# A change to a kernel

A Trainium2 kernel in raw Bass. Each change is traced through the code before it is run; then its result is given, and at the end why.

## The inputs

From the reference program:

~~~python
D_MODEL = 1024
BATCH = 1
SEQ = 256
DEPTH = 2
SSD_EXPAND = 2
SSD_D_INNER = SSD_EXPAND * D_MODEL
SSD_HEAD_DIM = 64
SSD_N_HEADS = SSD_D_INNER // SSD_HEAD_DIM
SSD_N_GROUPS = 4
SSD_HEADS_PER_GROUP = SSD_N_HEADS // SSD_N_GROUPS
SSD_D_STATE = 128
SSD_CONV_WIDTH = 4
SSD_CHUNK = 128
SSD_CONV_DIM = SSD_D_INNER + 2 * SSD_N_GROUPS * SSD_D_STATE
S5_WIDTH = D_MODEL
S5_GROUP = 16
S5_N_GROUPS = S5_WIDTH // S5_GROUP
S5_STATE = 64
S5_MIN_STEP = 0.001
S5_MAX_STEP = 0.1
S5_MAX_REAL = -1e-4
FFN_HIDDEN = 2816
RMS_EPS = 1e-6
IN_PROJ_DIM = SSD_D_INNER + SSD_CONV_DIM + SSD_N_HEADS + S5_WIDTH + 2 * D_MODEL
SPLITS = list(np.cumsum([SSD_D_INNER, SSD_CONV_DIM, SSD_N_HEADS, S5_WIDTH, D_MODEL]))
HEAD_DIM = 64
MIX_HEADS = 12
MIX_WIDTH = MIX_HEADS * HEAD_DIM
MEM_HEADS = 4
MEM_WIDTH = MEM_HEADS * HEAD_DIM
MEM_LEN = 256
CONV_WIDTH = 3
ROPE_DIM = HEAD_DIM // 4
ROPE_THETA = 500000.0
MOBA_BLOCK = 256
MOBA_TOPK = 3
MOBA_Q_CHUNK = 16
D_FF = 2816
N_EXPERTS = 8
def setup_inputs(seed=0):
    out = dict(first_inputs(seed))
    for name, value in second_inputs(seed + 1).items():
        if name != "x":
            out[name + "_2"] = value
    return out
def setup_inputs(seed=0):
    import zlib
    import numpy as np
    out = dict(_drawn_inputs(seed))
    spreads = {}
    factors = {'s5_lambda_re': 200.0,
     'ffn2_post_g': 2.894,
     's5_lambda_im': 22.128,
     's5_b_re': 32.28,
     's5_b_im': 29.122,
     's5_c_re': 30.408,
     's5_c_im': 27.168,
     's5_log_step': 24.528}
    for name, (base, spread) in spreads.items():
        noise = np.random.default_rng([zlib.crc32(name.encode()), seed]).standard_normal(out[name].shape)
        drawn = base * np.exp(spread * noise) if base else spread * noise
        out[name] = jnp.asarray(drawn.astype(out[name].dtype))
    for name, factor in factors.items():
        out[name] = (out[name] * factor).astype(out[name].dtype)
    return out
~~~

## The kernel

This version passes the check below. Parts that the changes do not touch are left out, as marked.

~~~python
from collections import defaultdict
from contextlib import ExitStack, contextmanager
import numpy as np
import concourse.bass as bass
from concourse import mybir
F32 = mybir.dt.float32
F32R = mybir.dt.float32r
BF16 = mybir.dt.bfloat16
I32 = mybir.dt.int32
ALU = mybir.AluOpType
ACT = mybir.ActivationFunctionType
AX_X = mybir.AxisListType.X
MULT, ADD, SUB, MIN, MAX, EQ = ALU.mult, ALU.add, ALU.subtract, ALU.min, ALU.max, ALU.is_equal
P = 128
T = 256
D = 1024
DT = D // P
DEPTH = 2
HID = 2816
STEPS = HID // 256
# ... lines 21 to 26 left out
RING = 3
# ... lines 28 to 49 left out
B_MEM, B_INA = 0, 4
B_WO1 = B_INA + 10
B_FFN = B_WO1 + 4
B_KV = B_FFN + 3 * STEPS
B_Q = B_KV + 6
B_WO2 = B_Q + 4
# ... lines 56 to 92 left out
    put("first", (N_EXPERTS - np.arange(N_EXPERTS))[None, :])
    return c
def causal_mask():
# ... lines 96 to 102 stand in the diff
        "sum_added": 2, "picked": 1, "y_copied": 1, "scatter_ready": 1, "down_used": 11, "gathered": 1,
        "front_used": 11, "back_used": 11, "hidden_turned": 11, "scatter_turned": 1, "scattered": 1, "raw_a":
        128, "raw_b": 64, "raw_c": 128, "front_in_1": 128, "back_in_1": 128, "front_in_2": 96, "back_in_2": 96,
        "down_in_1": 64, "down_in_2": 48, "hi_ready": 33, "xh_ready": 2, "moe_silu": 11, "kh_ready": 11,
        "dve_step": 1},
    "pass": {
        "front_ready": 88, "back_ready": 88, "down_ready": 88, "x_ready": 16, "staged": 88, "hidden_ready": 88,
        "sum_added": 16, "picked": 9, "y_copied": 8, "scatter_ready": 8, "down_used": 88, "gathered": 8,
        "front_used": 88, "back_used": 88, "hidden_turned": 88, "scatter_turned": 8, "scattered": 8, "raw_a":
        1024, "raw_b": 512, "raw_c": 1024, "front_in_1": 1024, "back_in_1": 1024, "front_in_2": 768,
# ... lines 113 to 119 stand in the diff
        "group_sq": 4, "acc_read": 2, "chunk_used": 123, "prm_psum": 1, "turned": 12, "gate_a": 22, "up_a": 22,
        "s5_psum": 1, "c_psum": 8, "in_psum": 8, "local_psum": 8, "e_psum": 8, "y5_psum": 8, "dtok_psum": 1,
        "gm_psum": 4, "cum_psum": 16, "xt_psum": 8, "y_psum": 16, "group_sum": 4},
    "moe_step": {
        "staged": 1, "front_ready": 1, "back_ready": 1, "down_ready": 1, "hidden_ready": 1, "down_used": 1,
# ... lines 125 to 138 left out
    def due(self, name, n=1):
        self.seen[name] += n
        return self._value(self.seen, name)
    def one(self, name):
        self.given[name] += 1
        return 1
# ... lines 145 to 148 left out
    def last(self, name):
        return self._value(self.given, name)
    @contextmanager
    def loop(self, eng, n, where):
        before = [dict(k) for k in (self.seen, self.given)]
# ... lines 154 to 177 left out
def build(nc, a, out):
    ctx = ExitStack()
    with ctx:
# ... lines 181 to 185 left out
        H = sb("H", [P, 2, D])
# ... lines 187 to 194 left out
        G = sb("G", [P, 16, T])
        conv_in = sb("conv_in", [P, 2, 2, T + 3])
        conv_out = sb("conv_out", [P, 2, 2, T])
        gain = conv_out[:, :, :, :].rearrange("p a b n -> p (a b n)")
# ... lines 199 to 208 left out
        eps = sb("eps", [P, 5])
        sums = sb("sums", [P, 3, 2])
        zero_bf = sb("zero_bf", [1, P], BF16)
        PS = ctx.enter_context(nc.psum_tensor("PS", [P, 8, 512], F32))
# ... lines 213 to 226 left out
        weighted, scaled, unused = by_token(U5[:, :, :]), by_token(G[:, 0:8, :]), by_token(G[:, 8:16, :])
        weighted_2, unused_2 = wk(0, 2, D), wk(4096, 2, D)
        BY_TOKEN, OUT_BY_TOKEN = (PS[:, b:b + 4, :].rearrange("p (t b) n -> p t (b n)", t=2) for b in (0, 4))
# ... lines 230 to 270 left out
        ins = flat(XC[:, 8:12, :]).rearrange("p (w n) -> p w n", w=8)
# ... lines 272 to 285 left out
        gmask = wk(3072, 2, 384)
        xt = wk(3840, 2, 2 * T)
# ... lines 288 to 294 stand in the diff
                 "gm_psum gm_ready xt_psum xt_ready cum_psum decay_ready masked y_psum y_ready "
                 "group_sq group_sum group_root group_ready acc_read glu_ready "
# ... lines 297 to 300 left out
                 "act_step dve_step pool_step pool_waited sp_waited out_sent").split()
        s = {n: ctx.enter_context(nc.semaphore(n)) for n in names}
        LANDED = ("raw_a", "raw_b", "raw_c")
# ... lines 304 to 314 left out
        def _(sp):
            n = Count()
            def load(slot, src, cols=2048, alone=False):
                sp.wait_ge(s["weights_ready"], n.due("weights_ready"))
                if alone:
                    sp.sem_inc(s["sp_waited"], 1)
                sp.dma_start(raw[:, slot, 0:cols].rearrange("p (k n) -> p k n", k=src.shape[1]), src)\
# ... lines 322 to 326 left out
            def load_gain(row):
                sp.dma_start(gain, row.to_broadcast([P, D])).then_inc(s["gain_in"], 16)
            def load_shift(row):
                sp.dma_start(shift, row.to_broadcast([P, D])).then_inc(s["gain_in"], 16)
# ... lines 331 to 341 left out
            def load_gains(l):
                row = 0
                for name in ("ffn1_pre_g", "ffn1_post_g", "mix_pre_g", "mix_post_g", "ffn2_pre_g", "ffn2_post_g",
                             "ssd_norm_g", "s5_d", "ssd_conv_b"):
                    src = a[name][l].rearrange("(k p) -> k p", p=P)
                    sp.dma_start(prm_rows[row:row + src.shape[0], 0, :], src).then_inc(s["gains_in"], 16)
                    row += src.shape[0]
                sp.dma_start(prm_rows[0:96, 1, :], a["ssd_conv_w"][l].rearrange("w (k p) -> (w k) p", p=P))\
                  .then_inc(s["gains_in"], 16)
# ... lines 351 to 367 left out
            sp.dma_start(H[:, :, :], a["x"][0].rearrange("(t p) d -> p t d", p=P)).then_inc(s["x_in"], 16)
            sp.dma_start(con[:, :], a["consts"]).then_inc(s["consts_in"], 16)
            load_gains(0)
            for l in range(DEPTH):
                ffn1 = a["ffn1_w_gate"][l], a["ffn1_w_up"][l], a["ffn1_w_down"][l]
                ffn_step(*ffn1, 0)
                sp.wait_ge(s["h_ready"], n.due("h_ready", 2))
# ... lines 375 to 388 left out
                for kind, i in GLU_ORDER:
                    src = chunk_r(a["w_branch_b"][l], 256 * i) if kind == "b" else \
# ... lines 391 to 402 left out
                sp.wait_ge(s["h_ready"], n.due("h_ready", 2))
# ... lines 404 to 431 left out
            sp.wait_ge(s["h_ready"], n.due("h_ready", 2))
# ... lines 433 to 436 left out
            for i in range(6):
                if i == 3:
                    sp.wait_ge(s["h_ready"], n.due("h_ready", 2))
# ... lines 440 to 471 left out
            for kind in ("front", "back"):
                sp.wait_ge(s["weights_ready"], n.due("weights_ready"))
                load_half(kind, 0, 0, MOE_RAW[kind][0], MOE_LANDED[kind][0])
            sp.wait_ge(s["weights_ready"], n.due("weights_ready"))
# ... lines 476 to 478 left out
            sp.wait_ge(s["h_ready"], n.due("h_ready", 2))
# ... lines 480 to 494 left out
            for t in range(2):
                sp.wait_ge(s["h_ready"], n.due("h_ready"))
                sp.dma_start(out[0][t * P:(t + 1) * P, :], H[:, t, :]).then_inc(s["out_sent"], 16)
            sp.wait_ge(s["out_sent"], n.due("out_sent", 32))
        @block.tensor
        def _(pe):
# ... lines 501 to 503 left out
            def warm(bank, count):
                for _ in range(count):
                    mm(PS[:, bank, 0:256], cst("ident"), con[:, 0:256], start=True, stop=True, skip_group_check=True)
# ... lines 507 to 510 left out
            def col_tile(dst, slot, u, width=256, tokens=T, fresh=False):
                for k in range(DT):
                    if fresh and k % 2 == 0:
                        pe.wait_ge(s["x_ready"], n.due("x_ready"))
                    last = product(dst, slot, x_hi[:, k, 0:tokens], x_lo[:, k, 0:tokens], k * width + u * P, k == 0)
                return last
            def c_chunk(c, tiles=2, width=256, fresh=False):
# ... lines 518 to 522 left out
                pe.wait_ge(s["weights_ready"], n.due("weights_ready"))
                for u in range(tiles):
                    last = col_tile(PS[:, bank, u * T:(u + 1) * T], c % RING, u, width, fresh=fresh and u == 0)
                last.then_inc(s["chunk_used"], n.one("chunk_used"))
# ... lines 527 to 531 left out
            def r_tile(slot, kt, k):
                for o in range(DT):
                    last = product(ACC[:, o, :], slot, k_hi[:, k, :], k_lo[:, k, :], kt * D + o * P, False)
                return last
            def r_chunk(c, i):
                pe.wait_ge(s["weights_ready"], n.due("weights_ready"))
                for kt in range(2):
                    pe.wait_ge(s["staged"], n.due("staged"))
                    last = r_tile(c % RING, kt, (2 * i + kt) % 4)
                last.then_inc(s["chunk_used"], n.one("chunk_used"))
            def token_chunk(c, i, bank=0):
                slot = c % RING
                pe.wait_ge(s["weights_ready"], n.due("weights_ready"))
                for kt in range(2):
                    pe.wait_ge(s["staged"], n.due("staged"))
                    for t in range(2):
                        hi, lo = (x[:, (2 * i + kt) % 4, t * P:(t + 1) * P] for x in (k_hi, k_lo))
                        for left, right in ((hi, w_hi), (hi, w_lo), (lo, w_hi)):
# ... lines 550 to 555 stand in the diff
                    pe.wait_ge(s[event], n.due(event))
                    for k in range(DT):
                        last = nc.tensor.transpose(ACC[:, k, t * P:(t + 1) * P], src[:, t, k * P:(k + 1) * P], cst("ident"))
                        if t and k % 2:
                            last.then_inc(s["turned"], n.one("turned"))
# ... lines 561 to 564 left out
            def sum_features(src, bank, tiles=DT):
                for k in range(tiles):
                    last = mm(PS[:, bank, 0:T], cst("ones"), src[:, k, :], start=(k == 0), stop=(k == tiles - 1))
                return last
            def turn_row(dst, src):
                return mm(dst, src, cst("ident", 32, 0, 32), start=True, stop=True, skip_group_check=True)
# ... lines 571 to 576 left out
            def ffn(rows=False):
                def step(first=False, turned=False):
                    pe.wait_ge(s["weights_ready"], n.due("weights_ready"))
                    col_tile(PS[:, 4, 0:T], 0, 0, fresh=first).then_inc(s["gate_a"], n.one("gate_a"))
                    if first:
                        zero_acc()
                    pe.wait_ge(s["weights_ready"], n.due("weights_ready"))
                    col_tile(PS[:, 5, 0:T], 1, 0).then_inc(s["up_a"], n.one("up_a"))
                    col_tile(PS[:, 6, 0:T], 0, 1).then_inc(s["chunk_used"], n.one("chunk_used"))
                    if turned:
                        pe.wait_ge(s["s5c_ready"], n.due("s5c_ready"))
                    col_tile(PS[:, 7, 0:T], 1, 1).then_inc(s["chunk_used"], n.one("chunk_used"))
# ... lines 589 to 687 left out
            def mixer():
# ... lines 689 to 718 left out
                pe.wait_ge(s["x_ready"], n.due("x_ready", 2))
# ... lines 720 to 729 left out
                warm(6, 10)
# ... lines 731 to 733 left out
            pe.sem_inc(s["chunk_used"], RING)
            n.given["chunk_used"] += RING
            n.due("weights_ready", RING)
            pe.wait_ge(s["consts_in"], 16)
            pe.wait_ge(s["setup_done"], n.due("setup_done"))
            with n.loop(pe, DEPTH, "layer"):
                pe.wait_ge(s["gains_in"], n.due("gains_in", 16 * 10))
                for i in range(2):
                    last = nc.tensor.transpose(PS[:, 7, 96 * i:96 * i + 96], prm_rows[0:96, i, :], cst("ident", 96, 0, 96))
                last.then_inc(s["prm_psum"], n.one("prm_psum"))
# ... lines 744 to 753 stand in the diff
                for k in range(DT):
                    hi, lo = (x[:, k, t * P:(t + 1) * P] for x in (x_hi, x_lo))
                    whi, wlo = (x[:, slot, k * 256:(k + 1) * 256] for x in (w_hi, w_lo))
# ... lines 757 to 760 left out
            def v_chunk(c):
# ... lines 762 to 766 left out
                pe.wait_ge(s["weights_ready"], n.due("weights_ready"))
                for t in range(2):
                    last = row_tile(PS[:, bank, t * T:(t + 1) * T], c % RING, t)
                last.then_inc(s["chunk_used"], n.one("chunk_used"))
            def turn_tokens(src):
                for k in range(DT):
                    for t in range(2):
                        last = nc.tensor.transpose(PS[:, 4 + k // 2, (k % 2) * T + t * P:(k % 2) * T + (t + 1) * P],
                                                   src[:, t, k * P:(k + 1) * P], cst("ident"))
                    if k % 2:
                        last.then_inc(s["turned"], n.one("turned"))
            def attention(heads, wait):
# ... lines 779 to 808 left out
                for p in range(pairs):
# ... lines 810 to 813 left out
                    if p == 0:
                        warm(6, wait)
# ... lines 816 to 819 left out
            n.due("h_ready", 6 * DEPTH)
            pe.wait_ge(s["mem_in"], n.due("mem_in", 16))
            turn_tokens(x_tok)
            for l in range(2):
                c_chunk(B_MEM + 2 * l, fresh=(l == 0))
                if l:
                    pe.wait_ge(s["h_ready"], n.peek("h_ready", 2))
                    pe.wait_ge(s["params2_in"], n.due("params2_in", 16 * 4))
                    nc.tensor.transpose(PS[:, 7, 0:ROWS2], prm_rows[0:ROWS2, 0, :], cst("ident", ROWS2, 0, ROWS2))\
                      .then_inc(s["prm_psum"], n.one("prm_psum"))
                    turn_stream(H, "h_ready")
# ... lines 831 to 834 left out
            pe.wait_ge(s["prm_ready"], n.due("prm_ready"))
            attention(heads_a, 15)
# ... lines 837 to 846 stand in the diff
                for t in tiles:
                    if swaps[0] >= 2:
# ... lines 849 to 859 left out
            warm(0, 8)
            swap(rope_at[10])
            pe.wait_ge(s["roped"], n.due("roped", 2))
            attention(heads_b, 5)
# ... lines 864 to 870 stand in the diff
                for k in (2 * b, 2 * b + 1):
                    for t in range(2):
# ... lines 873 to 875 left out
            warm(6, 4)
# ... lines 877 to 884 left out
            warm(6, 3)
            pe.wait_ge(s["routed"], n.due("routed"))
            passes = pe.value_load(n_pass[0:1, :].bitcast(I32), min_val=1, max_val=2)
            def gather(turned=True):
                if not turned:
                    pe.wait_ge(s["picked"], n.due("picked"))
                for k in range(DT):
                    for t in range(2):
                        last = mm(PS[:, 2 + k // 4, (k % 4) * P:(k % 4 + 1) * P], H[:, t, k * P:(k + 1) * P],
# ... lines 894 to 905 left out
            def half(kind, k0):
# ... lines 907 to 925 left out
            def down():
                d_ = MOE_SLOT["down"]
                pe.wait_ge(s["down_ready"], n.due("down_ready"))
                pe.wait_ge(s["staged"], n.due("staged"))
# ... lines 930 to 964 left out
            pe.wait_ge(s["weights_ready"], n.due("weights_ready", 2))
            with n.loop(pe, passes, "pass"):
# ... lines 967 to 970 left out
                pe.wait_ge(s["x_ready"], n.due("x_ready", 2))
# ... lines 972 to 974 left out
                with n.loop(pe, N_EXPERTS - 1, "expert"):
                    with n.loop(pe, STEPS - 3, "moe_step"):
                        step()
                    step(turns=True, gathers=True)
                    pe.wait_ge(s["x_ready"], n.due("x_ready", 2))
                    step()
                    step(scatters=True)
                with n.loop(pe, STEPS - 3, "moe_step"):
# ... lines 983 to 985 left out
                warm(3, 8)
# ... lines 987 to 989 left out
        def _(act):
            n = Count()
            fn = nc.scalar.activation
            pos = [-1]
            run = [0]
            def convert(slot, transfers=1):
                act.wait_ge(s[LANDED[slot]], n.due(LANDED[slot], 16 * transfers))
                act.wait_ge(s["chunk_used"], n.due("chunk_used"))
                pos[0] += 1
                fn(w_hi[:, slot, :], raw[:, slot, :], ACT.Copy).then_inc(s["hi_ready"], n.one("hi_ready"))
            def wait_used(c):
# ... lines 1001 to 1022 stand in the diff
                    act.wait_ge(s["turned"], n.due("turned"))
                    for k in (2 * b, 2 * b + 1):
                        last = fn(x_hi[:, k, :], ACC[:, k, :], ACT.Copy, scale=prm[:, g0 + k:g0 + k + 1])
# ... lines 1026 to 1038 stand in the diff
                    fn(act_out[:, 0, :], PS[:, 4, 0:T], ACT.Silu).then_inc(s["silu_done"], n.one("silu_done"))
                    wait_used(pos[0] + 1)
                    fn(act_out[:, 1, :], PS[:, 6, 0:T], ACT.Silu).then_inc(s["silu_done"], n.one("silu_done"))
                    for slot in range(slots):
                        convert(slot)
                    n.due("staged", 2)
                done = 0
                for j in sorted({*parts, STEPS - 2}):
                    with n.loop(act, j + 1 - done, "step"):
                        step(RING)
                    pos[0] += RING * (j - done)
# ... lines 1050 to 1053 left out
            def evict(dst, func):
                wait_used(pos[0] + 1)
# ... lines 1056 to 1062 left out
            def s5_angles():
                act.wait_ge(s["s5_step"], n.due("s5_step"))
                fn(s5row[:, 9, :], s5row[:, 8, :], ACT.Sin)
                fn(s5row[:, 10, :], s5row[:, 8, :], ACT.Abs).then_inc(s["act_step"], n.one("act_step"))
                act.wait_ge(s["act_step"], n.last("act_step"))
                fn(s5row[:, 10, :], s5row[:, 10, :], ACT.Sin, scale=-1.0, bias=eps[0:32, 1:2])\
                    .then_inc(s["s5_exp"], n.one("s5_exp"))
            def s5_tables():
                act.wait_ge(s["turns_ready"], n.due("turns_ready"))
                x, size, _ = turns
                fn(size, x, ACT.Abs).then_inc(s["act_step"], n.one("act_step"))
# ... lines 1074 to 1076 left out
                act.wait_ge(s["act_step"], n.last("act_step"))
# ... lines 1078 to 1087 left out
            def s5_inputs(t):
                act.wait_ge(s["in_psum"], n.due("in_psum"))
                view = lambda x: x.rearrange("p (w g n) -> p w g n", w=8, g=2)
                src, dst = view(PS[:, 0:2, :].rearrange("p b n -> p (b n)")), view(ins.rearrange("p w n -> p (w n)"))
# ... lines 1092 to 1114 left out
            def last_tap(i):
                wait_used(pos[0] + 1)
                if i not in CONV_ORDER[:2]:
                    act.wait_ge(s["silu_conv"], n.last("silu_conv"))
                for u in range(2):
                    t = 2 * i + u
                    fn(conv_out[:, i % 2, u, :], PS[:, 4 + run[0] % 2, u * T:(u + 1) * T], ACT.Identity,
                       scale=prm[:, 168 + t:169 + t], bias=prm[:, 72 + t:73 + t])
# ... lines 1123 to 1132 left out
            def ssd_decay(i):
# ... lines 1134 to 1137 left out
                for h in range(4):
# ... lines 1139 to 1144 left out
                    fn(d[:, T:T + P], row[:, P:T], ACT.Relu, scale=-1.0, bias=dt_tok[:, 3, hd:hd + 1])\
                        .then_inc(s["act_step"], n.one("act_step"))
                    act.wait_ge(s["act_step"], n.last("act_step"))
                    dd = d.rearrange("p (a n) -> p a n", n=P)[:, 0:3:2, :]
                    fn(dd, dd, ACT.Exp, scale=-1.0).then_inc(s["decay_ready"], n.one("decay_ready"))
# ... lines 1150 to 1153 left out
            def mixer():
                run[0] = 0
                for k, (kind, i) in enumerate(TICKS):
# ... lines 1157 to 1171 left out
                    if kind == "u":
                        wait_used(pos[0] + 1)
# ... lines 1174 to 1176 left out
                    if kind == "d":
                        wait_used(pos[0] + 1)
# ... lines 1179 to 1186 left out
                    if kind == "z":
                        if i < 2:
                            act.wait_ge(s["silu_conv"], n.last("silu_conv"))
                        wait_used(pos[0] + 1)
# ... lines 1191 to 1201 left out
                for g in range(GROUPS):
# ... lines 1203 to 1205 left out
                    fn(group_squares[g % 2], XC[:, 4 * g:4 * g + 4, :], ACT.Square)\
# ... lines 1207 to 1210 left out
                for i in range(2):
                    fn(x_hi[:, 4 * i:4 * i + 4, :], U5[:, 4 * i:4 * i + 4, :], ACT.Copy)\
                        .then_inc(s["xh_ready"], n.one("xh_ready"))
                for i in range(8):
                    convert((C_A + i) % RING)
                n.due("staged", 16)
                run[0] = 0
                for k, (kind, i) in enumerate(GLU_ORDER):
                    if kind == "v":
                        if i >= 2:
                            act.wait_ge(s["staged"], n.due("staged", 2))
# ... lines 1222 to 1225 left out
                n.due("staged", 4)
                for i in range(3):
                    convert((C_OUT + i) % RING)
                n.due("staged", 8)
            act.wait_ge(s["setup_done"], n.due("setup_done"))
            near_root()
            for l in range(DEPTH):
                pre_norm(0, (2,) if l else (0, 1, 2))
                pos[0] = -1
                ffn({3: (s5_exps,), 4: (s5_angles,), 6: (s5_tables,)})
# ... lines 1236 to 1242 stand in the diff
            run[0] = 0
            def split_stream(bank=0):
                for b in range(4):
                    act.wait_ge(s["turned"], n.due("turned"))
                    fn(flat(x_hi[:, 2 * b:2 * b + 2, :]), PS[:, bank + b, :], ACT.Copy)\
                        .then_inc(s["xh_ready"], n.one("xh_ready"))
            def layer_norm(split=True, late=None):
# ... lines 1250 to 1257 stand in the diff
                    convert(late)
            def attention(heads):
                pairs = len(heads) // 2
                for p in range(pairs + 2):
                    if p < pairs:
                        b = p % 2
                        act.wait_ge(s["att_max"], n.due("att_max"))
                        for u in range(2):
                            for t in range(2):
                                src = probs[:, b, u, t, :] if heads[2 * p][5] else PS[:, 2 * b + u, t * T:(t + 1) * T]
                                i = 2 * u + t
                                last = fn(probs[:, b, u, t, :], src, ACT.Exp, scale=ATTN_SCALE,
                                          bias=att_small[:, b, 4 + i:5 + i], accum_out=att_small[:, b, 8 + i:9 + i])
# ... lines 1271 to 1284 left out
            pos[0] = -1
            act.wait_ge(s["rope_ang"], n.due("rope_ang"))
            fn(rope_sin, rope_a, ACT.Sin)
            fn(rope_b, rope_a, ACT.Abs).then_inc(s["act_step"], n.one("act_step"))
            act.wait_ge(s["act_step"], n.last("act_step"))
            fn(rope_cos, rope_b, ACT.Sin, scale=-1.0, bias=eps[:, 1:2]).then_inc(s["rope_table"], n.one("rope_table"))
            for l in range(2):
                for i in range(2):
                    evict(G[:, 4 * i + 2 * l:4 * i + 2 * l + 2, :], ACT.Copy)
                    if l == 1 and i == 1:
                        act.wait_ge(s["prm_psum"], n.due("prm_psum"))
                        fn(prm[:, 0:ROWS2], PS[:, 7, 0:ROWS2], ACT.Copy).then_inc(s["prm_ready"], n.one("prm_ready"))
# ... lines 1297 to 1321 left out
            for b in range(4):
                act.wait_ge(s["turned"], n.due("turned"))
                fn(flat(squares[:, 2 * b:2 * b + 2, :]), PS[:, b, :], ACT.Copy).then_inc(s["logit_ready"], n.one("logit_ready"))
# ... lines 1325 to 1329 left out
            def expert_inputs():
                act.wait_ge(s["gathered"], n.due("gathered"))
                for i in range(2):
                    fn(x_hi[:, 4 * i:4 * i + 4, 0:P], PS[:, 2 + i, :].rearrange("p (k n) -> p k n", n=P), ACT.Copy)\
                        .then_inc(s["xh_ready"], n.one("xh_ready"))
# ... lines 1335 to 1365 left out
            act.wait_ge(s["chunk_used"], n.due("chunk_used"))
            with n.loop(act, passes, "pass"):
# ... lines 1368 to 1373 left out
                with n.loop(act, N_EXPERTS - 1, "expert"):
                    for j in range(2, STEPS - 1):
                        step(j)
                    step(STEPS - 1, inputs=True, turns=True)
                    step(0, copies=True)
                    step(1)
                for j in range(2, STEPS - 1):
                    step(j)
                step(STEPS - 1, turns=True)
                hidden_high()
                y_copy()
            layer_norm(split=False)
        @block.vector
        def _(dve):
            n = Count()
            v = nc.vector
            tt, ts, stt = v.tensor_tensor, v.tensor_scalar, v.scalar_tensor_tensor
            pos = [-1]
            def then(ins):
                ins.then_inc(s["dve_step"], n.one("dve_step"))
                dve.wait_ge(s["dve_step"], n.last("dve_step"))
            def convert(slot):
                dve.wait_ge(s["hi_ready"], n.due("hi_ready"))
                tt(w_lo[:, slot, :], raw[:, slot, :], w_hi[:, slot, :].bitcast(F32), SUB)\
                    .then_inc(s["weights_ready"], n.one("weights_ready"))
                n.due("chunk_used")
                pos[0] += 1
            def wait_used(c):
                dve.wait_ge(s["chunk_used"], n.peek("chunk_used", c - pos[0]))
            def low_parts(src):
                for i in range(2):
# ... lines 1405 to 1416 stand in the diff
                    convert(slots[0])
                if g0 == 0:
                    dve.wait_ge(s["prm_ready"], n.due("prm_ready"))
                for b in range(4):
                    dve.wait_ge(s["xh_ready"], n.due("xh_ready"))
                    for k in (2 * b, 2 * b + 1):
                        ins = stt(x_lo[:, k, :], ACC[:, k, :], prm[:, g0 + k:g0 + k + 1], x_hi[:, k, :].bitcast(F32), MULT, SUB)
# ... lines 1424 to 1437 stand in the diff
                make(k_hi[:, k, 0:tokens])
                then(make(stage[:, k % 2, 0:tokens]))
                tt(k_lo[:, k, 0:tokens], stage[:, k % 2, 0:tokens], k_hi[:, k, 0:tokens].bitcast(F32), SUB)\
                    .then_inc(s["staged"], n.one("staged"))
            def ffn(parts={}):
                def step(slots):
                    for u in range(2):
                        dve.wait_ge(s["silu_done"], n.due("silu_done"))
                        if u == 0:
                            dve.wait_ge(s["up_a"], n.due("up_a"))
                        else:
                            wait_used(pos[0] + 2)
# ... lines 1450 to 1453 left out
                for j in sorted({*parts, STEPS - 2}):
                    with n.loop(dve, j + 1 - done, "step"):
                        step(RING)
                    pos[0] += RING * (j - done)
# ... lines 1458 to 1557 left out
            def s5_projections():
                re, im = power[:, 0], power[:, 1]
                turned = lambda x: x.rearrange("p k q -> p q k")
# ... lines 1561 to 1675 left out
            def ssd_outputs(i):
                dve.wait_ge(s["c_evicted"], n.due("c_evicted"))
                for u in range(2):
# ... lines 1679 to 1681 left out
                    stt(XC[:, t, :], XC[:, t, :], 0.5, zbuf[i % 3][:, u, :], MULT, MULT).then_inc(s["y_ready"], n.one("y_ready"))
# ... lines 1683 to 1692 left out
            def split_inputs(src, c0, count=4, prepare=None):
                for i in range(5):
                    if i < 4:
# ... lines 1696 to 1699 left out
                        for u in range(2):
                            t = 2 * i + u
                            then(v.tensor_copy(k_hi[:, t % 4, :], src[:, t, :]))
                            tt(k_lo[:, t % 4, :], src[:, t, :], k_hi[:, t % 4, :].bitcast(F32), SUB)\
                                .then_inc(s["staged"], n.one("staged"))
# ... lines 1705 to 1775 left out
            v.memset(eps[:, 0:1], RMS_EPS)
            v.memset(eps[:, 1:2], HALF_PI)
            v.memset(eps[:, 2:3], LN_EPS)
            v.memset(eps[:, 3:4], 4 * RMS_EPS)
            v.memset(conv_in[:, :, :, :], 0.0)
            v.memset(zero_bf[:, :], 0.0).then_inc(s["setup_done"], n.one("setup_done"))
            dve.sem_inc(s["weights_ready"], RING)
            n.given["weights_ready"] += RING
            dve.wait_ge(s["x_in"], 16)
            dve.sem_inc(s["h_ready"], 2)
            n.given["h_ready"] += 2
            for l in range(DEPTH):
                pre_norm(0, (2,) if l else (0, 1, 2))
                pos[0] = -1
                tables_at = lambda *tiles: tuple((lambda t=t: s5_table(t)) for t in tiles)
                ffn({2: (s5_rows_a,), 3: (s5_rows_b,), 4: (s5_rows_c,), 5: (s5_columns, s5_turns), 6: (s5_powers,),
                     7: (s5_projections,), 8: (lambda: s5_bvecs(0), *tables_at(0)), 9: (*tables_at(1, 2, 3), lambda: v.memset(local, 0.0))})
# ... lines 1793 to 1799 stand in the diff
            def then_on(ins, event):
                ins.then_inc(s[event], n.one(event))
                dve.wait_ge(s[event], n.last(event))
            def split_stream(bank=0):
                for b in range(4):
# ... lines 1805 to 1820 stand in the diff
                    split_stream()
                if late is not None:
                    convert(late)
            def attention(heads):
                pairs = len(heads) // 2
                for p in range(pairs + 1):
# ... lines 1827 to 1838 left out
                    if p:
                        b = (p - 1) % 2
                        dve.wait_ge(s["att_exp"], n.due("att_exp"))
                        then(v.reciprocal(att_small[:, b, 0:4], att_small[:, b, 8:12]))
# ... lines 1843 to 1857 left out
            then(stt(rope_a, rope_b, -TWO_PI_HI, rope_a, MULT, ADD))
            then(stt(rope_a, rope_b, -TWO_PI_LO, rope_a, MULT, ADD))
# ... lines 1860 to 1865 left out
            dve.wait_ge(s["prm_ready"], n.due("prm_ready"))
            n.due("c_evicted", 4 + 6)
            for i in range(10):
                if i >= 7:
# ... lines 1870 to 1873 left out
                    for w in range(3):
                        for t in (2 * i - 14, 2 * i - 13):
# ... lines 1876 to 1878 left out
                            else:
                                ins = stt(tapped[:, t, :], gated[:, t, w:w + T], tap, tapped[:, t, :], MULT, ADD)
# ... lines 1881 to 1883 left out
                convert((B_INA + i) % RING)
            then(ins)
# ... lines 1886 to 1896 stand in the diff
                for t in tiles:
                    dve.wait_ge(s["rope_psum"], n.due("rope_psum"))
# ... lines 1899 to 1903 left out
                convert((B_KV + i) % RING)
                rope(rope_at.get(i, ()))
# ... lines 1906 to 1913 stand in the diff
                    ins = ts(pick[:, t, :], cst("iota", P, 0, P), cur[:, t:t + 1], None, EQ)
                return ins
# ... lines 1916 to 1918 left out
            def small(i):
# ... lines 1920 to 1922 left out
            def top(values, i, dst):
                then(v.tensor_reduce(small(i), values, AX_X, MAX))
                then(tt(dst, values, wide(i), EQ))
                then(tt(dst, dst, first, MULT))
                then(v.tensor_reduce(small(i + 1), dst, AX_X, MAX))
# ... lines 1928 to 1932 left out
            then(stt(rest, top1, -1e30, lg, MULT, ADD))
            top(rest, 2, top2)
            tt(small(4), small(2), small(0), SUB).then_inc(s["gate_diff"], n.one("gate_diff"))
            then_on(tt(chosen, top1, top2, ADD), "masks_ready")
            dve.wait_ge(s["route_exp"], n.due("route_exp"))
            then(ts(small(6), small(5), 1.0, None, ADD))
            then(v.reciprocal(small(6), small(6)))
            then(tt(small(7), small(6), small(5), MULT))
# ... lines 1941 to 1962 left out
            def expert_inputs():
                for i in range(2):
                    dve.wait_ge(s["xh_ready"], n.due("xh_ready"))
                    tt(x_lo[:, 4 * i:4 * i + 4, 0:P], PS[:, 2 + i, :].rearrange("p (k n) -> p k n", n=P),
                       x_hi[:, 4 * i:4 * i + 4, 0:P].bitcast(F32), SUB).then_inc(s["x_ready"], n.one("x_ready"))
# ... lines 1968 to 1976 left out
            def hidden_low():
                dve.wait_ge(s["kh_ready"], n.due("kh_ready"))
                tt(k_lo[:, 0:2, 0:P], PS[:, 6, 0:T].rearrange("p (k n) -> p k n", n=P),
                   k_hi[:, 0:2, 0:P].bitcast(F32), SUB).then_inc(s["staged"], n.one("staged"))
# ... lines 1981 to 2042 left out
            def then(ins):
                ins.then_inc(s["pool_step"], n.one("pool_step"))
                pool.wait_ge(s["pool_step"], n.last("pool_step"))
# ... lines 2046 to 2077 left out
~~~

## The check

Each version is built for the chip and then run in the instruction-level simulator with its race detector on. The run must end, and the outputs must be finite and agree with the reference within bounds. A version can fail by a data race, a semaphore race, a deadlock, NaN or inf, wrong values, a read of memory that it has not written, or a refusal by the build. The simulator fills memory that was never written with NaN and refuses most reads of bytes that still belong to an earlier tile. The race detector takes semaphore waits and drains, with what follows from them, as order. Queue order serves between TensorE's matmuls and transposes, except in the row-tile case below; on another engine it does not order a compute instruction's write after an earlier compute instruction's read, whatever the distance. It also counts as data races, when nothing orders them, two engines on one PSUM bank and 32-partition quadrant, reads included; two matmuls from different row tiles of one tiling mode into one bank and quadrant; and two Pool instructions in which different Q7 cores both read or both write the same 16 partitions, the cores being counted from each operand's start partition. A wait on an engine's compute instruction covers its earlier compute instructions. Most reads of SBUF or PSUM bytes last written under another tensor's name are refused, padding included.

## Change 1, to the kernel above

~~~diff
--- before.py
+++ after.py
@@ -96,7 +96,7 @@
     return np.where(np.arange(T)[None, :] <= np.arange(T)[:, None], 0.0, -1e30).astype(np.float32)
 PER = {
     "step": {
-        "weights_ready": 3, "staged": 2, "chunk_used": 3, "gate_a": 1, "up_a": 1, "raw_a": 16, "raw_b": 16,
+        "weights_ready": 3, "staged": 2, "chunk_used": 3, "half_summed": 1, "gate_a": 1, "up_a": 1, "raw_a": 16, "raw_b": 16,
         "raw_c": 16, "hi_ready": 3, "silu_done": 2, "dve_step": 2},
     "expert": {
         "front_ready": 11, "back_ready": 11, "down_ready": 11, "x_ready": 2, "staged": 11, "hidden_ready": 11,
@@ -113,7 +113,7 @@
         "back_in_2": 768, "down_in_1": 512, "down_in_2": 384, "hi_ready": 264, "xh_ready": 16, "moe_silu": 88,
         "kh_ready": 88, "dve_step": 10},
     "layer": {
-        "weights_ready": 123, "gains_in": 160, "prm_ready": 1, "scaled_ready": 6, "x_ready": 14, "staged": 76,
+        "weights_ready": 123, "half_summed": 26, "gains_in": 160, "prm_ready": 1, "scaled_ready": 6, "x_ready": 14, "staged": 76,
         "s5_ready": 1, "s5c_ready": 1, "c_ready": 8, "b_ready": 8, "c_evicted": 41, "cv_ready": 8, "in_ready":
         8, "local_masked": 8, "e_read": 8, "h5_ready": 8, "y5_done": 8, "dt_rows_ready": 1, "silu_conv": 12,
         "dtok_ready": 1, "decay_ready": 32, "xt_ready": 8, "masked": 32, "gm_ready": 4, "y_ready": 16,
@@ -288,7 +288,7 @@
         b_raw = XC[:, 4:8, :].rearrange("p k n -> p (k n)").rearrange("p (r q c) -> p r q c", r=2, c=16)
         c_raw = XC[:, 0:4, :].rearrange("p k n -> p (k n)").rearrange("p (r q n) -> p r q n", r=2, n=64)
         names = ("raw_a raw_b raw_c hi_ready weights_ready chunk_used consts_in x_in params_in params_done "
-                 "gains_in prm_psum prm_ready setup_done h_ready squared rooted xh_ready x_ready gain_in weighed scaled_ready turned logit_ready "
+                 "gains_in prm_psum prm_ready setup_done h_ready half_summed squared rooted xh_ready x_ready gain_in scaled_ready turned logit_ready "
                  "gate_a up_a silu_done staged c_evicted tap_done silu_conv c_ready c_psum b_ready in_psum in_ready cv_ready "
                  "local_psum local_masked damping_ready e_psum e_read turns_ready table_ready h5_ready y5_psum y5_done "
                  "s5_exp s5_step s5_psum s5_ready s5c_ready dt_step dt_act dt_rows_ready dtok_psum dtok_ready "
@@ -550,6 +550,8 @@
                             for b in range(2):
                                 last = mm(PS[:, bank + 2 * t + b, :], left, right[:, slot, kt * D + 512 * b:kt * D + 512 * (b + 1)],
                                           start=False, stop=True, skip_group_check=True)
+                        if kt == 1 and t == 0:
+                            last.then_inc(s["half_summed"], n.one("half_summed"))
                 last.then_inc(s["chunk_used"], n.one("chunk_used"))
             def turn_stream(src, event):
                 for t in range(2):
@@ -744,10 +746,10 @@
                 pe.wait_ge(s["prm_ready"], n.due("prm_ready"))
                 turn_stream(scaled, "scaled_ready")
                 ffn(rows=True)
-                warm(4, 16)
+                warm(4, 10)
                 turn_stream(scaled, "scaled_ready")
                 mixer()
-                warm(0, 16)
+                warm(0, 10)
                 turn_stream(scaled, "scaled_ready")
                 ffn()
             def row_tile(dst, slot, t):
@@ -837,10 +839,10 @@
             zero_acc()
             for i in range(4):
                 token_chunk(B_WO1 + i, i)
-            warm(4, 16)
+            warm(4, 10)
             turn_stream(H, "h_ready")
             ffn()
-            warm(4, 16)
+            warm(4, 10)
             turn_stream(H, "h_ready")
             swaps = [0]
             def swap(tiles):
@@ -864,7 +866,7 @@
             zero_acc()
             for i in range(4):
                 token_chunk(B_WO2 + i, i)
-            warm(4, 16)
+            warm(4, 10)
             turn_stream(H, "h_ready")
             for b in range(4):
                 pe.wait_ge(s["logit_ready"], n.due("logit_ready"))
@@ -1001,22 +1003,20 @@
                 act.wait_ge(s["chunk_used"], n.peek("chunk_used", c - pos[0]))
             def near_root():
                 fn(eps[:, 4:5], eps[:, 0:1], ACT.Sqrt)
-            def root(bias, scale):
-                act.wait_ge(s["act_step"], n.last("act_step"))
-                fn(sums[:, 1, :], sums[:, 0, :], ACT.Sqrt, bias=eps[:, bias:bias + 1], scale=scale)\
+            def root(src, t, small, scale, spare=unused, event="act_step", **how):
+                fn(spare[:, t, :], src[:, t, :], ACT.Square, accum_out=sums[:, 0, t:t + 1], **how)\
+                    .then_inc(s[event], n.one(event))
+                act.wait_ge(s[event], n.last(event))
+                fn(sums[:, 1, t:t + 1], sums[:, 0, t:t + 1], ACT.Sqrt, bias=eps[:, small:small + 1], scale=scale)\
                     .then_inc(s["rooted"], n.one("rooted"))
-            def square_sum(src, t, event, spare=unused, **how):
-                last = fn(spare[:, t, :], src[:, t, :], ACT.Square, accum_out=sums[:, 0, t:t + 1], **how)
-                last.then_inc(s[event], n.one(event))
             def pre_norm(g0, slots):
-                for t in range(2):
-                    act.wait_ge(s["h_ready"], n.due("h_ready"))
-                    square_sum(H, t, "act_step")
                 if g0 == 0:
                     act.wait_ge(s["prm_psum"], n.due("prm_psum"))
                     fn(prm[:, :], PS[:, 7, 0:192], ACT.Copy).then_inc(s["prm_ready"], n.one("prm_ready"))
                     act.wait_ge(s["prm_ready"], n.last("prm_ready"))
-                root(0, 1.0 / D)
+                for t in range(2):
+                    act.wait_ge(s["h_ready"], n.due("h_ready"))
+                    root(H, t, 0, 1.0 / D)
                 if len(slots) > 1:
                     convert(slots[0])
                 for b in range(4):
@@ -1026,13 +1026,14 @@
                     last.then_inc(s["xh_ready"], n.one("xh_ready"))
                 for slot in slots[-2:]:
                     convert(slot)
-            def post_norm(half, acc=BY_TOKEN):
+            def post_norm(half, acc=BY_TOKEN, chunks=STEPS):
                 near_root()
-                wait_used(pos[0] + 1)
-                square_sum(acc, 0, "squared")
-                act.wait_ge(s["weighed"], n.due("weighed"))
-                square_sum(acc, 1, "act_step")
-                root(3 if half else 0, (4.0 if half else 1.0) / D)
+                for t in range(2):
+                    if t == 0:
+                        act.wait_ge(s["half_summed"], n.due("half_summed", chunks))
+                    else:
+                        wait_used(pos[0] + 1)
+                    root(acc, t, 3 if half else 0, (4.0 if half else 1.0) / D, event="squared")
             def ffn(parts={}):
                 def step(slots):
                     act.wait_ge(s["gate_a"], n.due("gate_a"))
@@ -1236,7 +1237,7 @@
                 post_norm(True)
                 pre_norm(16, (2,))
                 mixer()
-                post_norm(False, OUT_BY_TOKEN)
+                post_norm(False, OUT_BY_TOKEN, 4)
                 pre_norm(32, ((C_OUT + 3) % RING,))
                 ffn()
                 post_norm(True)
@@ -1250,8 +1251,7 @@
                 near_root()
                 for t in range(2):
                     act.wait_ge(s["centered"], n.due("centered"))
-                    square_sum(H, t, "act_step", unused_2, bias=sums[:, 2, t:t + 1])
-                root(2, 1.0 / D)
+                    root(H, t, 2, 1.0 / D, unused_2, bias=sums[:, 2, t:t + 1])
                 if split:
                     split_stream()
                 if late is not None:
@@ -1405,12 +1405,12 @@
                     dve.wait_ge(s["xh_ready"], n.due("xh_ready"))
                     tt(x_lo[:, 4 * i:4 * i + 4, :], src[:, 4 * i:4 * i + 4, :], x_hi[:, 4 * i:4 * i + 4, :].bitcast(F32), SUB)\
                         .then_inc(s["x_ready"], n.one("x_ready"))
-            def inverse_root():
+            def inverse_root(t):
                 dve.wait_ge(s["rooted"], n.due("rooted"))
-                then(v.reciprocal(sums[:, 1, :], sums[:, 1, :]))
+                then(v.reciprocal(sums[:, 1, t:t + 1], sums[:, 1, t:t + 1]))
             def pre_norm(g0, slots):
-                inverse_root()
                 for t in range(2):
+                    inverse_root(t)
                     ts(scaled[:, t, :], H[:, t, :], sums[:, 1, t:t + 1], None, MULT)\
                         .then_inc(s["scaled_ready"], n.one("scaled_ready"))
                 if len(slots) > 1:
@@ -1424,14 +1424,13 @@
                     ins.then_inc(s["x_ready"], n.one("x_ready"))
                 for slot in slots[-2:]:
                     convert(slot)
-            def post_norm(acc=BY_TOKEN):
+            def post_norm(acc=BY_TOKEN, chunks=STEPS):
                 dve.wait_ge(s["gain_in"], n.due("gain_in", 16))
-                wait_used(pos[0] + 1)
-                tt(weighted[:, 1, :], acc[:, 1, :], gain, MULT).then_inc(s["weighed"], n.one("weighed"))
-                dve.wait_ge(s["squared"], n.due("squared"))
-                tt(weighted[:, 0, :], acc[:, 0, :], gain, MULT)
-                inverse_root()
+                n.due("half_summed", chunks)
                 for t in range(2):
+                    dve.wait_ge(s["squared"], n.due("squared"))
+                    then(tt(weighted[:, t, :], acc[:, t, :], gain, MULT))
+                    inverse_root(t)
                     stt(H[:, t, :], weighted[:, t, :], sums[:, 1, t:t + 1], H[:, t, :], MULT, ADD)\
                         .then_inc(s["h_ready"], n.one("h_ready"))
             def stage_k(k, make, tokens=T):
@@ -1793,7 +1792,7 @@
                 post_norm()
                 pre_norm(16, (2,))
                 mixer()
-                post_norm(OUT_BY_TOKEN)
+                post_norm(OUT_BY_TOKEN, 4)
                 pre_norm(32, ((C_OUT + 3) % RING,))
                 ffn()
                 post_norm()
@@ -1805,16 +1804,18 @@
                     dve.wait_ge(s["xh_ready"], n.due("xh_ready"))
                     tt(flat(x_lo[:, 2 * b:2 * b + 2, :]), PS[:, bank + b, :], flat(x_hi[:, 2 * b:2 * b + 2, :]).bitcast(F32), SUB)\
                         .then_inc(s["x_ready"], n.one("x_ready"))
-            def layer_norm(src, split=True, late=None):
+            def layer_norm(src, chunks=0, split=True, late=None):
                 for t in range(2):
+                    if chunks and t == 0:
+                        dve.wait_ge(s["half_summed"], n.due("half_summed", chunks))
+                    if chunks and t == 1:
+                        wait_used(pos[0] + 1)
                     then(stt(H[:, t, :], H[:, t, :], ALPHA, src[:, t, :], MULT, ADD, accum_out=sums[:, 0, t:t + 1]))
                     then_on(ts(sums[:, 2, t:t + 1], sums[:, 0, t:t + 1], -1.0 / D, None, MULT), "centered")
                 dve.wait_ge(s["gain_in"], n.due("gain_in", 32))
                 for t in range(2):
-                    ins = stt(weighted_2[:, t, :], H[:, t, :], sums[:, 2, t:t + 1], gain, ADD, MULT)
-                then(ins)
-                inverse_root()
-                for t in range(2):
+                    then(stt(weighted_2[:, t, :], H[:, t, :], sums[:, 2, t:t + 1], gain, ADD, MULT))
+                    inverse_root(t)
                     stt(H[:, t, :], weighted_2[:, t, :], sums[:, 1, t:t + 1], shift, MULT, ADD)\
                         .then_inc(s["h_ready"], n.one("h_ready"))
                 if split:
@@ -1886,11 +1887,9 @@
             n.due("c_evicted")
             attention(heads_a)
             split_inputs(XC, B_WO1, 3)
-            wait_used(B_WO1 + 3)
-            layer_norm(BY_TOKEN, late=(B_WO1 + 3) % RING)
+            layer_norm(BY_TOKEN, 4, late=(B_WO1 + 3) % RING)
             ffn()
-            wait_used(pos[0] + 1)
-            layer_norm(BY_TOKEN, late=2)
+            layer_norm(BY_TOKEN, STEPS, late=2)
             dve.wait_ge(s["rope_table"], n.due("rope_table"))
             swaps = [0]
             def rope(tiles):
@@ -1906,8 +1905,7 @@
             rope(rope_at[10])
             attention(heads_b)
             split_inputs(XC, B_WO2, 3)
-            wait_used(B_WO2 + 3)
-            layer_norm(BY_TOKEN, split=False)
+            layer_norm(BY_TOKEN, 4, split=False)
             first = cst("first")[:, None, :].to_broadcast([P, 2, N_EXPERTS])
             def gather_pick():
                 for t in range(2):
~~~

### Trace

1. Hunks in order.
- `PER["step"]`: `half_summed` 1 per trip.
- `PER["layer"]`: `half_summed` 26.
- `names`: adds `half_summed`, drops `weighed`.
- `token_chunk`: increments `half_summed` on the last matmul of kt=1, t=0 (banks `bank`, `bank+1`).
- PE, four places: `warm` counts go from 16 to 10 (banks 4 and 0, same banks).
- ACT `root`: per-tile Square into `sums[:, 0, t]`, own wait, Sqrt into `sums[:, 1, t]`, `rooted` +1 per tile.
- ACT `pre_norm`: the `prm` copy from bank 7 moves ahead of the `h_ready` waits.
- ACT `post_norm`: waits on `half_summed` for t=0 and `wait_used` for t=1; `squared` twice.
- ACT mixer call passes chunks=4; ACT `layer_norm` takes the root per tile.
- DVE `inverse_root(t)`, `pre_norm`, `post_norm`: per tile; DVE's `wait_used` and `weighed` are removed.
- DVE `layer_norm`: the PE waits move inside; its callers pass 4, STEPS, 4.

2. Counts. STEPS = 2816 // 256 = 11. Per layer: 11 + 4 + 11 = 26, matching the constant. ACT waits for 11, 15, 26 in layer 0 and 37, 41, 52 in layer 1. DVE adds the same with `n.due("half_summed", chunks)`, so its `layer_norm` waits are 56, 67, 71, and PE gives 4 (B_WO1), 11, 4 (B_WO2). The calls of `token_chunk` inside `ffn` and `mixer` are left out. `rooted` is now given twice and waited for twice per norm. `squared` is given twice per `post_norm` and waited for twice. The printed counts agree.

3. PSUM in `post_norm`. `BY_TOKEN` puts t=0 on banks 0–1 and t=1 on banks 2–3; `OUT_BY_TOKEN` uses 4–5 and 6–7. Does ACT read a bank PE is still writing? After the `half_summed` matmul of the last chunk, `token_chunk` writes only `bank + 2 * t + b` with t=1. The Trainium skill, "TensorE: Matmul & The Clock Gate", states that matmuls complete in program order, so that increment covers all earlier writes to the t=0 banks. DVE reads `acc[:, t, :]` after `squared` for that t, so ACT's read is complete and PE's writes are covered through it. ACT's Square 1 (banks 2–3) may overlap DVE's read of banks 0–1, which are disjoint. `warm(4, …)` after a `BY_TOKEN` sum and `warm(0, …)` after the mixer use the other half. The PSUM side closes.

4. The early start. With only `half_summed` seen, DVE writes `weighted[:, 0, :]` (U5) and `H[:, 0, :]`, and ACT writes `unused[:, 0, :]` (G). PE's remaining matmuls read `k_hi`, `k_lo`, `w_hi`, `w_lo`. The allocations of those and of `wk` are left out.

5. `sums[:, 0, t]`. ACT's Square in `pre_norm` overwrites what Sqrt t of `post_norm` read. Sqrt t increments `rooted`, DVE waits in `inverse_root(t)`, then gives `h_ready`, which ACT waits on before `root(H, t, …)`. Ordered. In the other direction, Sqrt t of `pre_norm` reaches Square t of `post_norm` through `scaled_ready`, `turned`, and the later matmuls.

6. `sums[:, 1, t]` from `post_norm` to `pre_norm`. DVE's `stt(H[:, t, :], weighted…, sums[:, 1, t:t + 1], …)` reads it and increments `h_ready`. ACT's next Sqrt t follows the wait on that value, per tile. DVE's `ts(scaled[:, t, :], H[:, t, :], …)` follows `rooted` t, which follows `h_ready` t. `then(tt(weighted…))` now orders the multiply before the `stt`. No gap is found here.

7. `prm` copy. It no longer follows the `h_ready` waits. `prm_psum` follows `gains_in`; the SP lines that place `load_gains(1)` are left out. On ACT it follows the two `root` calls of the prior `post_norm`, hence the whole ffn on PE, which waited on `x_ready` from DVE's last printed `prm` readers. `near_root` writes `eps[:, 4:5]`, and the waits on `squared` or `act_step` that come after each call cover it.

8. DVE `layer_norm`, first loop, first call (after B_WO1). For t=0: wait `half_summed` ≥ 56, `stt` writes `H[:, 0, :]` and `sums[:, 0, 0]`, `ts` reads `sums[:, 0, 0]`, writes `sums[:, 2, 0]`, gives `centered`. ACT's Square overwrites `sums[:, 0, 0]` after `centered`: ordered. For t=1, `wait_used(pos[0] + 1)` replaces `wait_used(B_WO1 + 3)`. `split_inputs(XC, B_WO1, 3)` has its `convert` calls left out; if it converts three slots, `pos[0]` is B_WO1+2 and the values agree.

9. Second loop: is a read of `H` still open when `H` is overwritten? ACT reads `H[:, t, :]` in Square t. DVE's final `stt(H[:, t, :], weighted_2…)` follows `inverse_root(t)`. The wait on `rooted` t is a wait on Sqrt t, which covers Square t. DVE's own read of `H[:, t, :]` in `stt(weighted_2…)` sits under `then`. Both tiles are ordered.

10. `sums[:, 1, t]` between successive layer norms. ACT Sqrt t now writes right after `centered` t. The earlier reader is DVE's final `stt` t of the previous norm. `centered` is incremented by a later DVE compute instruction, and the check says a wait on an engine's compute instruction covers its earlier compute instructions. Closed.

11. `weighted_2` is `wk(0, 2, D)` and `unused_2` is `wk(4096, 2, D)`, 2048 elements each, so DVE's and ACT's writes are disjoint. They are written after the same `centered` events as before, except that ACT's write of `unused_2[:, 0, :]` starts earlier, as in step 4. The same holds for the DVE overwrite of `H[:, 0, :]` in the first loop.

12. Cycles. `post_norm`: PE → `half_summed` → Square 0 → `squared` → DVE multiply; Sqrt 0 → `rooted` → `h_ready`. ACT then waits on `chunk_used`, which PE gives without needing either engine, both `staged` waits for the chunk having passed. `layer_norm`: DVE gives both `centered` before waiting on `rooted`; ACT needs only `centered` t for root t. No cycle.

13. Semaphore order. `half_summed` has a single incrementer, PE, in queue order. `squared` and `rooted` come from ACT only, and ACT waits on each Square before its Sqrt. `Count.loop` is left out, so its handling of the changed `squared` and `rooted` is not visible; PE, the only engine with the "layer" loop, uses neither. The last `layer_norm` call on DVE is not printed; the diff leaves it unchanged, and `chunks=0` adds no wait. A positional `split` there would now land in `chunks`, but every printed call uses keywords.

14. Values. Each tile gets the same Square, scale, bias column and reciprocal as before; `small` replaces the parameter name `bias` so that `**how` can carry `bias`. `warm` output is overwritten or unused.

15. Weighing. No printed line gives a fault. The riskiest new access is the read of the t=0 banks while PE still writes the t=1 banks; it is closed by `last.then_inc(s["half_summed"], …)` at kt=1, t=0 and by the disjoint banks `bank + 2 * t + b`. The remaining risk lies in left-out lines: aliasing of U5, G and `wk`, the `prm` readers, and the `pos` value in step 8. The version is expected to pass.

Verdict before the run: it passes the check (chance of passing: 77 in 100).

### Result

The version passed the check. It also gave the right result on a Trainium2 chip.

## Why change 1 passed

A near version failed with a data race:

~~~text
PsumBankConflict: PSUM bank conflict (core 0): Activation READ(PS) and the earlier DVE READ(PS) both use PSUM bank 0, partitions 0-31, and nothing orders them: the earlier instruction is DVE instruction #228 and engine Activation is only synchronized with DVE instructions through #225.
Prior Instruction I-12437 : DVE TensorTensor wait:S[half_summed]>=11 out=[dt.float32@U5_set:[[2048, 128], [1, 1024]]] in=[dt.float32@PS_set:[[4096, 128], [1, 1024]], dt.float32@conv_out_set:[[1024, 128], [1, 1024]]] op=AluOpType.mult 
[cut]
~~~

From that version to this one:

~~~diff
--- before.py
+++ after.py
@@ -289,5 +289,5 @@
         c_raw = XC[:, 0:4, :].rearrange("p k n -> p (k n)").rearrange("p (r q n) -> p r q n", r=2, n=64)
         names = ("raw_a raw_b raw_c hi_ready weights_ready chunk_used consts_in x_in params_in params_done "
-                 "gains_in prm_psum prm_ready setup_done h_ready half_summed rooted xh_ready x_ready gain_in scaled_ready turned logit_ready "
+                 "gains_in prm_psum prm_ready setup_done h_ready half_summed squared rooted xh_ready x_ready gain_in scaled_ready turned logit_ready "
                  "gate_a up_a silu_done staged c_evicted tap_done silu_conv c_ready c_psum b_ready in_psum in_ready cv_ready "
                  "local_psum local_masked damping_ready e_psum e_read turns_ready table_ready h5_ready y5_psum y5_done "
@@ -1004,8 +1004,8 @@
             def near_root():
                 fn(eps[:, 4:5], eps[:, 0:1], ACT.Sqrt)
-            def root(src, t, small, scale, spare=unused, **how):
+            def root(src, t, small, scale, spare=unused, event="act_step", **how):
                 fn(spare[:, t, :], src[:, t, :], ACT.Square, accum_out=sums[:, 0, t:t + 1], **how)\
-                    .then_inc(s["act_step"], n.one("act_step"))
-                act.wait_ge(s["act_step"], n.last("act_step"))
+                    .then_inc(s[event], n.one(event))
+                act.wait_ge(s[event], n.last(event))
                 fn(sums[:, 1, t:t + 1], sums[:, 0, t:t + 1], ACT.Sqrt, bias=eps[:, small:small + 1], scale=scale)\
                     .then_inc(s["rooted"], n.one("rooted"))
@@ -1034,5 +1034,5 @@
                     else:
                         wait_used(pos[0] + 1)
-                    root(acc, t, 3 if half else 0, (4.0 if half else 1.0) / D)
+                    root(acc, t, 3 if half else 0, (4.0 if half else 1.0) / D, event="squared")
             def ffn(parts={}):
                 def step(slots):
@@ -1427,9 +1427,8 @@
             def post_norm(acc=BY_TOKEN, chunks=STEPS):
                 dve.wait_ge(s["gain_in"], n.due("gain_in", 16))
-                dve.wait_ge(s["half_summed"], n.due("half_summed", chunks))
-                tt(weighted[:, 0, :], acc[:, 0, :], gain, MULT)
-                wait_used(pos[0] + 1)
-                tt(weighted[:, 1, :], acc[:, 1, :], gain, MULT)
+                n.due("half_summed", chunks)
                 for t in range(2):
+                    dve.wait_ge(s["squared"], n.due("squared"))
+                    then(tt(weighted[:, t, :], acc[:, t, :], gain, MULT))
                     inverse_root(t)
                     stt(H[:, t, :], weighted[:, t, :], sums[:, 1, t:t + 1], H[:, t, :], MULT, ADD)\
~~~

The place most likely to break is `post_norm`, where ScalarE (the Square in `root`) and VectorE (`tt(weighted[:, t, :], acc[:, t, :], gain, MULT)`) both read the same two PSUM banks of tile t. The deciding rule is in the check's statement and in the Trainium skill, "PSUM — Partial Sum Buffer": two engines on one bank and quadrant at once collide, read against read included, and a colliding reader can get wrong data.

The version holds because `root(acc, t, …, event="squared")` increments `squared` on the Square's completion, and DVE runs `dve.wait_ge(s["squared"], n.due("squared"))` before its multiply of tile t. The accesses to the sum's four banks left concurrent with each other, ACT's Square or DVE's multiply on t=0 against PE's writes on t=1, and DVE's multiply on t=0 against ACT's Square on t=1, fall on disjoint banks (0–1 against 2–3, or 4–5 against 6–7).

The near version had no `squared`. For tile 0 neither engine waited on the other: both waited on `half_summed` (DVE also on `gain_in`), so both could read bank 0 at once. The message shows it: I-12437, a DVE multiply waiting on `half_summed` ≥ 11, reads PS and writes U5, which is `weighted[:, 0, :]` in the first `post_norm`. The Activation read is not printed, but in `post_norm` ACT reads bank 0 only in the Square of `acc[:, 0, :]`, and its next PSUM reads, in `pre_norm`, come after its waits on `h_ready`, which DVE gives after that multiply. The original kernel was protected by `squared` for t=0 and `weighed` for t=1.

The trace in hindsight. The forecast was right. Step 3 decided it: "DVE reads `acc[:, t, :]` after `squared` for that t" is the order the near version lacked. Step 15 ranked the PE write against the t=0 read as riskiest and did not name the ACT–DVE read pair, which is where the near version failed. One detail of step 1 is false: the diff lowers the `warm` count in five places, not four (four calls on bank 4 and one on bank 0); nothing in the forecast rested on it. Steps 2, 4, 7, 8, 11 and 13 rested on left-out lines: the `token_chunk` calls, aliasing of U5, G and `wk`, the place of `load_gains(1)`, the `pos` value, `Count.loop`. The pass settles these for the check: counts match and no aliasing race was reported.

To carry over. When a change releases two engines earlier onto a matmul result by one new semaphore, check that ScalarE and VectorE reads of the same PSUM bank are still ordered against each other, not only against TensorE's writes.
